# A change to a kernel

A Trainium2 kernel in raw Bass. Each change is traced through the code before it is run; then its result is given, and at the end why.

## The inputs

From the reference program:

~~~python
D_MODEL = 1024
BATCH = 1
SEQ = 2048
DEPTH = 1
DEC_BATCH = 8
DEC_SEQ = 8
PAST_LEN = 2048
PAGE_SIZE = 128
D_MIX = D_MODEL
D_A = D_MIX // 2
HEAD_DIM_A = 64
N_HEADS_A = D_A // HEAD_DIM_A
DILATED_CONFIGS = ((128, 1), (512, 4), (2048, 16))
WINDOW_MAX = 2048
ATTN_BLOCK = 128
ATTN_SCALE = HEAD_DIM_A ** -0.5
NUM_BUCKETS = 32
REL_MAX_DIST = 2048
D_B = D_MIX - D_A
N_HEADS_B = 4
HEAD_V_B = D_B // N_HEADS_B
EXPAND_B = 128
D_F = N_HEADS_B * EXPAND_B
GLA_CHUNK = 64
IN_WIDTHS = (D_A, D_A, D_A, D_A, D_F, D_F, D_B, D_B)
D_IN = sum(IN_WIDTHS)
IN_SPLITS = [int(s) for s in np.cumsum(IN_WIDTHS)[:-1]]
ALPHA = (2.0 * DEPTH) ** 0.25
BETA = (8.0 * DEPTH) ** -0.25
NORM_EPS = 1e-5
kernel_name = "hymba_dilated_hgrn2_deepnorm_step"
_drawn_inputs = setup_inputs
def setup_inputs(seed: int = 0) -> dict:
    key = jax.random.key(seed)
    ks = jax.random.split(key, 12)
    win_buf = min(WINDOW_MAX, PAST_LEN)
    x_prompt = jax.random.normal(ks[0], (BATCH, SEQ, D_MODEL), jnp.float32)
    x_sample = jax.random.normal(ks[1], (DEC_BATCH, DEC_SEQ, D_MODEL), jnp.float32)
    cache_k = jax.random.normal(ks[2], (DEPTH, DEC_BATCH, win_buf, N_HEADS_A, HEAD_DIM_A), jnp.float32)
    cache_v = jax.random.normal(ks[3], (DEPTH, DEC_BATCH, win_buf, N_HEADS_A, HEAD_DIM_A), jnp.float32) * BETA
    state_hgrn = jax.random.normal(ks[4], (DEPTH, DEC_BATCH, N_HEADS_B, EXPAND_B, HEAD_V_B), jnp.float32) * 0.5
    col_scale = jnp.ones((D_IN,), jnp.float32)
    col_scale = col_scale.at[2 * D_A:3 * D_A].set(BETA)
    col_scale = col_scale.at[4 * D_A + 2 * D_F:4 * D_A + 2 * D_F + D_B].set(BETA)
    w_in = jax.random.normal(ks[5], (DEPTH, D_MODEL, D_IN), jnp.float32) * (D_MODEL ** -0.5) * col_scale
    w_out = jax.random.normal(ks[6], (DEPTH, D_MIX, D_MODEL), jnp.float32) * (D_MIX ** -0.5) * BETA
    rel_bias = jax.random.normal(ks[7], (NUM_BUCKETS, N_HEADS_A), jnp.float32) * 0.5
    lb_param = jax.random.normal(ks[8], (DEPTH + 1, D_F), jnp.float32) * 0.5
    hgrn_norm_g = 1.0 + 0.05 * jax.random.normal(ks[9], (DEPTH, HEAD_V_B), jnp.float32)
    ln_g = 1.0 + 0.05 * jax.random.normal(ks[10], (DEPTH, D_MODEL), jnp.float32)
    ln_b = 0.02 * jax.random.normal(ks[11], (DEPTH, D_MODEL), jnp.float32)
    return {"x_prompt": x_prompt, "x_sample": x_sample, "cache_k": cache_k, "cache_v": cache_v,
            "state_hgrn": state_hgrn, "w_in": w_in, "w_out": w_out, "rel_bias": rel_bias,
            "lb_param": lb_param, "hgrn_norm_g": hgrn_norm_g, "ln_g": ln_g, "ln_b": ln_b}
def setup_inputs(seed=0):
    import zlib
    import numpy as np
    out = dict(_drawn_inputs(seed))
    spreads = {}
    factors = {'rel_bias': 8.0, 'hgrn_norm_g': 4.879, 'ln_b': 2.835}
    for name, (base, spread) in spreads.items():
        noise = np.random.default_rng([zlib.crc32(name.encode()), seed]).standard_normal(out[name].shape)
        drawn = base * np.exp(spread * noise) if base else spread * noise
        out[name] = __import__('jax').numpy.asarray(drawn.astype(out[name].dtype))
    for name, factor in factors.items():
        out[name] = (out[name] * factor).astype(out[name].dtype)
    return out
~~~

## The kernel

This version passes the check below. Parts that the changes do not touch are left out, as marked.

~~~python
from contextlib import ExitStack
import numpy as np
import concourse.bass as bass
from concourse import mybir
F32 = mybir.dt.float32
F32R = mybir.dt.float32r
I32 = mybir.dt.int32
ALU = mybir.AluOpType
ACT = mybir.ActivationFunctionType
AX = mybir.AxisListType.X
P = 128
D = 1024
KD = D // P
T = 2048
NB, NT = 8, 8
TS = NB * NT
TT = T + TS
HA, DA = 8, 64
WA = HA * DA
NG = HA // 2
HB, DB = 4, 128
WB = HB * DB
WIN = 2048
DILS = (1, 4, 16)
NC = len(DILS)
BAND = 128
WROWS = WIN // (2 * NT)
BUCKETS, MAX_DIST = 32, 2048
SCALE = DA ** -0.5
ALPHA = 2.0 ** 0.25
EPS = 1e-5
NEG = -1e30
NCT = 16
WN = 2048
OW = DA + 2
CH = 128
SEG = 512
# ... lines 38 to 41 left out
LB = 3 * BAND
XCOLS = 424
FIRST_COPIES = 11
LD = WIN + 2 * NT
# ... lines 46 to 81 left out
    def sb(name, shape, dt=F32, side="left"):
        return ctx.enter_context(nc.sbuf_tensor(name, shape, dt, side=side))
    def ps(name, shape):
        return ctx.enter_context(nc.psum_tensor(name, shape, F32))
    def sem(name):
        return ctx.enter_context(nc.semaphore(name))
    return sb, ps, sem
def natural_raw(spare):
    x, w = 2 * KD * P, KD * 512
    return (spare[:, 0:x].rearrange("p (u k n) -> p u k n", u=2, k=KD),
            spare[:, x:x + w].rearrange("p (k n) -> p k n", k=KD))
def shift_window(eng, win, n, copied):
    b, (keys, old_keys, values, old_values) = n // 2, win
    if n % 2:
        half = WIN // 2
        eng.dma_start(values[b, 0:half, :], old_values[b, NT:half + NT, :]).then_inc(copied, 16)
        eng.dma_start(values[b, half:WIN - NT, :], old_values[b, half + NT:WIN, :]).then_inc(copied, 16)
# ... lines 99 to 105 stand in the diff
    KP = KD // NPC
# ... lines 107 to 121 stand in the diff
        qk_hi, qk_lo = sem("qk_hi"), sem("qk_lo")
        part_free = [sem(f"part_free{m}") for m in range(3)]
        parts = spare[:, 0:3 * T].bitcast(F32R).rearrange("p (m t) -> p m t", m=3)
# ... lines 125 to 127 left out
        with nc.Block() as block:
            @block.sync
            def _(sp):
# ... lines 131 to 150 left out
                for m in range(3):
                    sp.wait_ge(part_free[m], 16 * len(range(m, 4 * NG, 3)))
                xraw_n, wraw_n = natural_raw(spare)
                sp.dma_start(xraw_n[:, 0, :, 0:TS], xT[:, :, T:TT]).then_inc(nx_landed[0], 16)
                for k in range(KD):
                    sp.dma_start(wraw_n[:, k], w_n[:, k, 0:512]).then_inc(nw_landed[k], 16)
# ... lines 157 to 164 stand in the diff
                for ct in range(2 * NG):
                    full = stage[:, ct % 2, 0:T]
# ... lines 167 to 201 left out
            def _(pe):
                with pe.Fori(0, NCT // 2) as i:
                    for u in range(2):
                        ct = 2 * i + u
                        pe.wait_ge(w_split, ct + 1)
                        for j, (c0, n) in enumerate(chunks):
                            pe.wait_ge(bank_free, NCH * ct + j + 1)
                            for k in range(KD):
                                if k % KP == 0:
                                    pe.wait_ge(x_split, NPC * j + k // KP + 1)
                                for a, (w, x) in enumerate(((whi, xhi), (whi, xlo), (wlo, xhi))):
                                    mm = pe.matmul(acc[:, j, 0:n], w[:, u, k], x[:, k, c0:c0 + n],
# ... lines 214 to 216 left out
            def _(act):
# ... lines 218 to 223 left out
                for ct in range(NCT):
                    u, func = ct % 2, ACT.Copy if ct < 8 else ACT.Silu if ct < 12 else ACT.Sigmoid
                    act.wait_ge(stage_free[u], 16 * (ct // 2 + 1))
                    if 2 <= ct < 2 * NG + 2:
                        act.wait_ge(qk_lo, ct - 1)
                    for j, (c0, n) in enumerate(chunks):
                        act.wait_ge(chunk_done, NCH * ct + j + 1)
                        nc.scalar.activation(stage[:, u, c0:c0 + n], acc[:, j, 0:n], func).then_inc(bank_free, 1)
# ... lines 232 to 238 stand in the diff
    FAR = WIN - 512
    NL, NH = WROWS * NT, (WIN - FAR) // 2
    NK = NL + NH + NT
    Q = 32
    ktiles = ([slice(r, NL, NT) for r in range(NT)] + [slice(NL + r * P, NL + (r + 1) * P) for r in range(NH // P)]
              + [slice(NL + NH, NK)])
    rows_of = [P] * (NT + NH // P) + [NT]
    NKT, NVL = len(ktiles), 2 + NH // P
    NLV = len(LEVELS)
    NV = NC * LB + LD
    parts = [(x, min(512, NV - x)) for x in range(0, NV, 512)]
    HG = 3
    DELTA = HG + 7
    FIRST, EACH = DELTA + 11, 5
    LAST = FIRST + EACH * (NB - 1)
# ... lines 254 to 261 left out
    with nc.cleanup_on_exit(), ExitStack() as ctx:
        sb, ps, _ = region(ctx, nc)
        sem = nc.alloc_semaphore
        whi, wlo = sb("nwhi", [P, KD, 2 * H], F32R), sb("nwlo", [P, KD, 2 * H], F32R)
        xraw, wraw = natural_raw(spare)
        xhi, xlo = sb("nxhi", [P, 2, KD, P], F32R), sb("nxlo", [P, 2, KD, P], F32R)
# ... lines 268 to 274 stand in the diff
            sem(f"b_{n}") for n in ("one", "landed", "product", "copied", "kept", "repeated"))
        h_landed, hv_landed, stored, chain, bounded, exped = (
            sem(f"s_{n}") for n in ("landed", "v_landed", "stored", "chain", "bounded", "exped"))
        fk_done, q1_done, widened, a_done, a_kept = (sem(f"s_{n}") for n in ("fk_done", "q1_done", "widened", "a_done", "a_kept"))
# ... lines 279 to 281 left out
        v_landed, const, bias_landed, zeroed, q_done, qk_done, min_done, nm_done = (
            sem(f"d_{n}") for n in ("v_landed", "const", "bias_landed", "zeroed", "q_done", "qk_done", "min_done", "nm_done"))
        e_done, r_done, t_done, pt_done, pv_done, o_done = (
            sem(f"d_{n}") for n in ("e_done", "r_done", "t_done", "pt_done", "pv_done", "o_done"))
        with ExitStack() as early:
            sb, _, _ = region(early, nc)
            lbp, lbs_ = sb("s_lbp", [P, 2, HB]), first["bounds"]
            masks = sb("s_masks", [TS, NLV + 1, TS], I32)
            rowm, h_ident = sb("s_rowm", [TS, NB]), sb("s_ident", [P, P])
            q, sg, v = sb("s_q", [P, HB, TS]), sb("s_sg", [P, HB, TS]), sb("s_v", [TS, WB])
            S0 = first["qg"][:, 0:NB * WB].rearrange("p (b h v) -> p b h v", b=NB, h=HB)
            khm = first["qg"][0:TS, NB * WB:2 * NB * WB].rearrange("p (b w) -> p b w", b=NB)
# ... lines 294 to 311 stand in the diff
        vec_dram = nc.dram_tensor("bias_vec", [HA, NV], F32, kind="Internal").ap()
        flat = lambda ap: ap.rearrange("p h t -> p (h t)")
        with nc.Block() as block:
            @block.sync
            def _(sp):
                def load_x(j):
                    n, u, t = rows(j), j % 2, tile_of(j) * P
                    if j >= 2:
                        sp.wait_ge(x_split, j - 1)
                    sp.dma_start(xraw[:, u, :, 0:n], a["xT"][:, :, t:t + n]).then_inc(x_landed[u], 16)
                def load_w(r, k):
                    if r >= 1:
                        sp.wait_ge(w_split, KD * (r - 1) + k + 1)
                    sp.dma_start(wraw[:, k], a["w_n"][:, k, r * H:(r + 1) * H]).then_inc(w_landed[k], 16)
                def store(j):
                    n, u, t, c = rows(j), j % 2, tile_of(j) * P, j // NTL * 2 * H
                    sp.wait_ge(evacuated, 2 * j + 2)
                    sp.dma_start(projN[t:t + n, c:c + 2 * H], stage[0:n, u]).then_inc(stage_free[u], 16)
# ... lines 330 to 337 stand in the diff
                    for h in range(HA):
                        r, c = Q * (h // 2) + NT * (h % 2), DA * (h % 2)
                        sp.dma_start(attn_s[s * NT:(s + 1) * NT, h * DA:(h + 1) * DA],
                                     out[r:r + NT, s % 2, c:c + DA]).then_inc(out_free[s % 2], 16)
                sp.dma_start(exp_sb[:], a["expand"]).then_inc(b_landed, 16)
                sp.wait_ge(b_one, 1)
# ... lines 344 to 356 stand in the diff
                                load_w(3, k)
                        store(j)
                    if n == 2:
                        sp.wait_ge(stage_free[0], 16)
                        sp.dma_start(v[:], projN[T:TT, WB:2 * WB]).then_inc(hv_landed, 16)
                    if n == HG:
                        sp.wait_ge(b_kept, 16)
# ... lines 364 to 374 left out
                    if n == LAST + 1:
                        sp.wait_ge(qk_done, NB)
                        for dst, src in ((first["lmask"], a["lmask"]), (first["dmask"], a["dmask"]), (first["ident"], a["ident"])):
                            sp.dma_start(dst[:], src).then_inc(first["const"], 16)
# ... lines 379 to 406 stand in the diff
                        pool.dma_start(kwin_s[b, c * P:(c + 1) * P, 1, WROWS - 1],
                                       projT[NG + c, :, T + b * NT:T + (b + 1) * NT]).then_inc(moved, 16)
                pool.wait_ge(stage_free[0], 16 * (NTL // 2 + 1))
                pool.wait_ge(stage_free[1], 16 * (NTL // 2))
                pool.dma_start(vwin_p, projN[0:T, 0:WA]).then_inc(v_out, 16)
# ... lines 412 to 417 stand in the diff
            def _(dve):
                tt = nc.vector.tensor_tensor
                def split_x(j):
                    n, u = rows(j), j % 2
                    dve.wait_ge(x_landed[u], 16 * (j // 2 + 1))
# ... lines 423 to 427 left out
                def split_w(r, k):
                    c = slice(r % 2 * H, (r % 2 + 1) * H)
                    dve.wait_ge(w_hi, KD * r + k + 1)
                    tt(wlo[:, k, c], wraw[:, k], whi[:, k, c].bitcast(F32), ALU.subtract).then_inc(w_split, 1)
                def keep(n):
                    dve.wait_ge(a_done, n + 1)
                    if n == 0:
                        dve.wait_ge(mems, 1)
                    else:
                        dve.wait_ge(a_kept, n)
# ... lines 438 to 444 stand in the diff
                    dve.wait_ge(exped, 1)
                    tt(lbs_[:, 0], lbp[:, 0], lbp[:, 1], ALU.add).then_inc(chain, 1)
                    dve.wait_ge(chain, 3)
                    nc.vector.reciprocal(lbs_[:, 0], lbs_[:, 0]).then_inc(chain, 1)
                    dve.wait_ge(chain, 4)
                    tt(lbs_[:, 1], lbp[:, 0], lbs_[:, 0], ALU.mult).then_inc(chain, 1)
# ... lines 451 to 569 left out
            def _(act):
# ... lines 571 to 581 left out
                def round_w(r, k):
                    c = slice(r % 2 * H, (r % 2 + 1) * H)
                    act.wait_ge(w_landed[k], 16 * (r + 1))
                    nc.scalar.activation(whi[:, k, c], wraw[:, k], ACT.Copy).then_inc(w_hi, 1)
# ... lines 586 to 593 left out
                def decays():
                    act.wait_ge(chain, 2)
                    nc.scalar.activation(lbp[:], lbp[:], ACT.Exp).then_inc(exped, 1)
                    act.wait_ge(bounded, 1)
                    for h in range(HB):
                        nc.scalar.activation(kd[:, h], sg[:, h], ACT.Identity, bias=lbs_[:, 2, h:h + 1], scale=lbs_[:, 3, h:h + 1])
                        ins = nc.scalar.activation(fd[:, h], sg[:, h], ACT.Identity, bias=lbs_[:, 1, h:h + 1], scale=lbs_[:, 2, h:h + 1])
                    ins.then_inc(fk_done, 1)
                def turn(s, first, last):
                    for t0, t1 in ((0, 4), (4, 8)) if first else ((8, NKT - 1), (NKT - 1, NKT)):
                        w, c = rows_of[t0], (t0 % 4) * P
                        ins = nc.scalar.activation(probT[0:w, t0:t1].rearrange("p a r -> p (a r)"),
                                                   t_ps[0:w, t0 // 4 % 2, c:c + (t1 - t0) * P], ACT.Copy)
                    ins.then_inc(pt_done, 1)
                for r in range(2):
                    for k in range(KD):
                        round_w(r, k)
                for n in range(NGR):
                    evacuate(n)
# ... lines 613 to 621 stand in the diff
                        act.wait_ge(kt_done, 1)
                        nc.scalar.activation(khn[:], kt_ps, ACT.Copy).then_inc(khn_done, 1)
                    if n == DELTA - 1:
# ... lines 625 to 638 left out
                    if c == 0:
# ... lines 640 to 642 left out
                        nc.scalar.activation(prob[:], prob[:], ACT.Exp, bias=nm[:], scale=-1.0, accum_out=den[:]).then_inc(e_done, 1)
                    if c == 2:
                        act.wait_ge(t_done, 2 * s + 1)
                        act.wait_ge(pv_done, s)
                        turn(s, True, False)
# ... lines 648 to 653 stand in the diff
                    j, g = divmod(n, 2)
                    u, m, r = j % 2, rows(j), 2 * (j // NTL) + g
                    if g == 0:
                        pe.wait_ge(x_split, j + 1)
                    if n >= 2:
                        pe.wait_ge(evacuated, n - 1)
                    for k in range(KD):
                        if j % NTL == 0:
                            pe.wait_ge(w_split, KD * r + k + 1)
                        for b, (x, w) in enumerate(((xhi, whi), (xhi, wlo), (xlo, whi))):
                            mm = pe.matmul(acc[0:m, n % 2], x[:, u, k, 0:m], w[:, k, g * H:(g + 1) * H],
                                           start=(k == 0 and b == 0), stop=(k == KD - 1 and b == 2))
                    mm.then_inc(group_done, 1)
                def level(n):
# ... lines 668 to 670 left out
                    elif n == 1:
                        pe.wait_ge(q1_done, 1)
# ... lines 673 to 675 left out
                    for h in range(HB):
                        mm = pe.matmul(a_ps[n % 2][:, h], kd[:, h], (q if n == 0 else qd)[:, h], start=True, stop=True)
                    mm.then_inc(a_done, 1)
# ... lines 679 to 685 stand in the diff
                            pe.matmul(o, qem[:, s, h], S0[:, s, h], start=(s == 0), stop=False)
                        mm = pe.matmul(o, at[:, h], v[:, h * DB:(h + 1) * DB], start=False, stop=True)
                    mm.then_inc(ho_done, 1)
                def delta(s):
# ... lines 690 to 692 left out
                    for h in range(HB):
                        mm = pe.matmul(ds_ps[:, s % 2, h * DB:(h + 1) * DB], khm[:, s, h * DB:(h + 1) * DB],
                                       v[:, h * DB:(h + 1) * DB], start=True, stop=True)
                    mm.then_inc(ds_done, 1)
                def scores(s):
# ... lines 698 to 705 left out
                    for n, c, w, keys in ((0, 0, 512, lambda g: klow[:, u, g, 0:512]), (1, 0, 512, lambda g: klow[:, u, g, 512:NL]),
                                          (2, 0, NH, lambda g: khigh[:, u, g]), (2, NH, NT, lambda g: ks[:, g, s * NT:(s + 1) * NT])):
                        for g in range(NG):
                            mm = pe.matmul(s_ps[g * Q:(g + 1) * Q, n, c:c + w], qb[:, g, s], keys(g), start=True, stop=True)
# ... lines 710 to 764 left out
    u, t0 = s % 2, s * SEG
# ... lines 766 to 771 left out
def load_bias(sp, rep_p, bias_u, g, landed):
    L = HA * NC * LB
# ... lines 774 to 785 left out
def hgrn_prompt(nc, projT, projN, o_b, state_out, first, win, copied, split_qk, rep_p, ident_d, keep):
    NG2 = HB // 2
    ND = 2 * NG2
    NL = len(PLEVELS)
    NA = ND + NL * NG2
    NU = NL * NG2
    with ExitStack() as ctx:
        sb, ps, sem = region(ctx, nc)
# ... lines 794 to 811 stand in the diff
        TURN, DELTA, OUT = (0, 1, 2, 3), (4, 6, 8, 10), (5, 7, 9, 11)
        with nc.Block() as block:
            @block.sync
            def _(sp):
# ... lines 816 to 825 stand in the diff
                def store(s):
                    u, t0 = s % 2, s * SEG
                    sp.wait_ge(o_out, NCK * (s + 1))
                    sp.dma_start(o_b[t0:t0 + SEG, :].rearrange("(c p) v -> p c v", p=P), ost[:, u]).then_inc(ost_free[u], 16)
# ... lines 830 to 843 left out
            def _(act):
                def decays(s):
                    u = s % 2
                    act.wait_ge(qk_landed[u], 32 * (s // 2 + 1))
                    if s >= 2:
# ... lines 849 to 859 stand in the diff
                        act.wait_ge(t_done, NCK * s + c + 1)
                        if s >= 2:
                            act.wait_ge(ds_done, NCK * (s - 2) + c + 1)
                            act.wait_ge(keep["ms_done"], NCK * (s - 2) + c + 1)
                        nc.scalar.activation(khn[:, u, c], t_ps[:], ACT.Copy).then_inc(khn_done, 1)
                    if s >= 2:
                        act.wait_ge(ost_free[u], 16 * (s // 2))
                    for c in range(NCK):
# ... lines 868 to 871 left out
                        act.wait_ge(ds_done, n + 1)
                        for h in range(HB):
# ... lines 874 to 881 stand in the diff
                        decays(s + 2)
                    for n in range(FIRST_COPIES + 2 * s, min(FIRST_COPIES + 2 * s + 2, 2 * NB)):
                        shift_window(act, win, n, copied)
            @block.gpsimd
            def _(pool):
                nc.gpsimd.memset(at[:], 0.0).then_inc(zeroed, 1)
                load_pair(pool, split_qk, keep["plain"][0], 0, 0, keep["pair_landed"][0])
            @block.vector
            def _(dve):
                tt = nc.vector.tensor_tensor
                nc.vector.memset(S[:, 0], 0.0).then_inc(s_done, 1)
# ... lines 893 to 908 stand in the diff
                    qv, kv, fv = (pair(x, u, g, h) for x in (qd, kd, fd))
                    nb = 2 * SEG // (2 * h)
                    tt(qv[:, :, 1], qv[:, :, 1], fv[:, :, 0, h - 1:h].to_broadcast([P, nb, h]), ALU.mult)
                    tt(kv[:, :, 0], kv[:, :, 0], fv[:, :, 1, h - 1:h].to_broadcast([P, nb, h]), ALU.mult).then_inc(k_upd, 1)
                    dve.wait_ge(k_upd, NU * s + NG2 * n + g + 1)
                    tt(fv[:, :, 1, h - 1], fv[:, :, 1, h - 1], fv[:, :, 0, h - 1], ALU.mult).then_inc(upd_done, 1)
                def keep(s, j):
# ... lines 916 to 929 left out
                    nc.vector.copy_predicated(dst, m, src).then_inc(mask_done, 1)
                def advance(s, c):
                    u, i = s % 2, NCK * s + c
                    dve.wait_ge(ds_done, i + 1)
                    dve.wait_ge(s_done, i + 1)
                    if i >= 1:
# ... lines 936 to 942 stand in the diff
                    first_products(s)
                    for j in range(NA):
                        dve.wait_ge(a_done, NA * s + j + 1)
# ... lines 946 to 955 left out
            def _(pe):
                def score(s, j):
                    u, i = s % 2, NA * s + j
                    if i >= 3:
                        pe.wait_ge(mask_done, i - 2)
                    if j < ND:
                        g, x = divmod(j, 2)
# ... lines 963 to 969 stand in the diff
                    n, g = divmod(j - ND, NG2)
                    pe.wait_ge(q1_done, NG2 * s + g + 1) if n == 0 else pe.wait_ge(upd_done, NU * s + NG2 * (n - 1) + g + 1)
                    for a in range(2 * NCK):
                        c, h = a // 2, 2 * g + a % 2
# ... lines 974 to 980 stand in the diff
                    pe.wait_ge(upd_done, NU * (s + 1))
# ... lines 982 to 988 stand in the diff
                    pe.wait_ge(khn_done, i + 1)
                    pe.wait_ge(v_landed[u], 16 * (s // 2 + 1))
                    if i >= 2:
                        pe.wait_ge(s_done, i)
                    for h in range(HB):
                        cols = slice(h * DB, (h + 1) * DB)
                        mm = pe.matmul(s_ps[:, i % 2, cols], khn[:, u, c, cols], v[:, u, c, cols], start=True, stop=True)
                    mm.then_inc(ds_done, 1)
                def read_out(s, c):
# ... lines 998 to 1002 left out
                    for h in range(HB):
                        cols = slice(h * DB, (h + 1) * DB)
                        pe.matmul(o_ps[:, i % 2, cols], qd[:, u, h, c * CH:(c + 1) * CH], S[:, i % 2, h], start=True, stop=False)
                        mm = pe.matmul(o_ps[:, i % 2, cols], at[:, u, h // 2, 2 * c + h % 2], v[:, u, c, cols], start=False, stop=True)
                    mm.then_inc(o_done, 1)
# ... lines 1008 to 1014 stand in the diff
                            if j in TURN:
                                turn_keys(s - 1, TURN.index(j))
# ... lines 1017 to 1025 left out
def attention_prompt(nc, split_qk, projN, rep_p, w_o, attn_s, o_b, norm_g, partials, keep):
    NBK = T // P
# ... lines 1028 to 1051 left out
        sb, ps, sem = region(ctx, nc)
        plain, ident, bias, v = keep["plain"], keep["ident"], keep["bias"], keep["v"]
        stage = sb("a_stage", [P, NC, NBK, 2, OW])
        v.append(sb("a_v1", [P, NC, NBK, P]))
        prob = sb("a_prob", [P, 4, 2, 2 * P])
        probT = sb("a_probT", [P, 3, 4, P])
# ... lines 1058 to 1060 left out
        s_ps, t_ps, o_ps = ps("a_s_ps", [P, 3, 512]), ps("a_t_ps", [P, 3, 512]), ps("a_o_ps", [P, 2, 512])
        landed = keep["v_landed"]
        stage_free = keep["stage_free"]
        w_landed, w_hi, w_lo = keep["w_landed"], keep["w_hi"], keep["w_lo"]
        s_done, p_done, p_turn, e_done = (sem(f"a_{n}") for n in ("s_done", "p_done", "p_turn", "e_done"))
        t_done, pt_done, pv_done, o_out = (sem(f"a_{n}") for n in ("t_done", "pt_done", "pv_done", "o_out"))
        pair_landed, bias_landed, const = keep["pair_landed"], keep["bias_landed"], keep["const"]
# ... lines 1068 to 1256 left out
def merge_and_project(nc, x_all, partials, projN, o_b, ln_g, ln_b, y, copied, keep):
    NTL = T // P
    H = 512
# ... lines 1260 to 1262 left out
    with ExitStack() as ctx:
        sb, ps, sem = region(ctx, nc)
        ident, first = keep["ident"], keep["first"]
# ... lines 1266 to 1277 left out
        t_ps, z_ps = ps("m_t_ps", [P, 2, 2, H]), ps("m_z_ps", [P, 2, 2, H])
        const = sem("m_const")
        landed, x_landed = ([sem(f"m_{n}{u}") for u in range(3)] for n in ("landed", "x_landed"))
# ... lines 1281 to 1297 left out
        with nc.Block() as block:
# ... lines 1299 to 1305 left out
                def load_x(p):
                    n, r0 = rows_in[p], row0_of[p]
                    sp.dma_start(xt[0:n, p % 3], x_all[r0:r0 + n, :]).then_inc(x_landed[p % 3], 16)
# ... lines 1309 to 1517 left out
            def _(pe):
# ... lines 1519 to 1528 left out
                def project(p):
# ... lines 1530 to 1533 left out
                    for k in range(KD):
# ... lines 1535 to 1539 left out
                        for a, (m, ww) in enumerate(((mhi, whi), (mhi, wlo), (mlo, whi))):
                            for g in range(2):
                                mm = pe.matmul(z_ps[0:n, w, g], m[:, w, k, 0:n], ww[:, g * H:(g + 1) * H],
# ... lines 1543 to 1547 left out
def build(nc, a, o):
    dram = lambda name, shape: nc.dram_tensor(name, shape, F32, kind="Internal").ap()
    projT = dram("projT", [NCT, P, TT])
    projN = dram("projN", [TT, WN])
    split_qk = nc.dram_tensor("split_qk", [2 * NG, 2, P, T], F32R, kind="Internal").ap()
    win = (o["kwin_s"], a["cache_kT"], o["vwin_s"], a["cache_v"])
    rep_p, rep_d = dram("rep_p", [P, HA, NC * LB]), dram("rep_d", [NT, HA, LD])
    o_b = dram("o_b", [TT, WB])
    attn_s = dram("attn_s", [TS, WA])
    partials = dram("partials", [NC, T, HA, OW])
# ... lines 1558 to 1566 stand in the diff
        right = region(whole, nc)[0]
        for n in ("ms", "rs", "half"):
            keep[n] = right(f"k_{n}", [P, T // P, HB], side="right")
        with ExitStack() as ctx:
# ... lines 1571 to 1584 stand in the diff
            keep["plain"], keep["v"], keep["bias"] = [plain0], [v0], [bias0]
            hgrn_prompt(nc, projT, projN, o_b, o["hgrn_p"], first, win, copied, split_qk, rep_p, a["ident"], keep)
        plain1, sorted1 = right("a_plain1", [P, 3, T], F32R, side="right"), right("a_sorted1", [P, 3, T], F32R, side="right")
# ... lines 1588 to 1625 left out
    ins = {k[3:]: nc.dram_tensor(k, v.shape, mybir.dt.from_np(v.dtype), kind="ExternalInput").ap()
           for k, v in arrays.items()}
# ... lines 1628 to 1636 left out
~~~

## The check

Each version is built for the chip and then run in the instruction-level simulator with its race detector on. The run must end, and the outputs must be finite and agree with the reference within bounds. A version can fail by a data race, a semaphore race, a deadlock, NaN or inf, wrong values, a read of memory that it has not written, or a refusal by the build. The simulator fills memory that was never written with NaN and refuses most reads of bytes that still belong to an earlier tile. The race detector takes semaphore waits and drains, with what follows from them, as order. Queue order serves between TensorE's matmuls and transposes, except in the row-tile case below; on another engine it does not order a compute instruction's write after an earlier compute instruction's read, whatever the distance. It also counts as data races, when nothing orders them, two engines on one PSUM bank and 32-partition quadrant, reads included; two matmuls from different row tiles of one tiling mode into one bank and quadrant; and two Pool instructions in which different Q7 cores both read or both write the same 16 partitions, the cores being counted from each operand's start partition. A wait on an engine's compute instruction covers its earlier compute instructions. Most reads of SBUF or PSUM bytes last written under another tensor's name are refused, padding included.

## Change 1, to the kernel above

~~~diff
--- before.py
+++ after.py
@@ -99,7 +99,7 @@
     else:
         eng.dma_start(keys[b, :, 0], old_keys[b, :, 1]).then_inc(copied, 16)
         eng.dma_start(keys[b, :, 1, 0:WROWS - 1], old_keys[b, :, 0, 1:WROWS]).then_inc(copied, 16)
-def project_transposed(nc, xT, w_t, projT, split_qk, win, copied, spare, w_n, nw_landed, nx_landed):
+def project_transposed(nc, xT, w_t, projT, split_qk, win, copied, spare, w_n, nw_landed, nx_landed, stage_free):
     CW = XCOLS
     NCH = -(-TT // CW)
     NPC = 4
@@ -107,15 +107,14 @@
     chunks = [(j * CW, min(CW, TT - j * CW)) for j in range(NCH)]
     with ExitStack() as ctx:
         sb, ps, sem = region(ctx, nc)
+        stage = sb("stage", [P, 2, TT])
         xhi, xlo = sb("xhi", [P, KD, TT], F32R), sb("xlo", [P, KD, TT], F32R)
         xraw = spare[:].rearrange("p (u n) -> p u n", u=2)
         wraw = sb("wraw", [P, 2, KD, P])
         whi, wlo = sb("whi", [P, 2, KD, P], F32R), sb("wlo", [P, 2, KD, P], F32R)
-        stage = sb("stage", [P, 2, TT])
         acc = ps("acc", [P, NCH, 512])
         w_landed = [sem(f"w_landed{u}") for u in range(2)]
         x_landed = [sem(f"x_landed{m}") for m in range(2 * NPC)]
-        stage_free = [sem(f"stage_free{u}") for u in range(2)]
         w_hi, w_split = sem("w_hi"), sem("w_split")
         x_hi, x_split = sem("x_hi"), sem("x_split")
         chunk_done, bank_free = sem("chunk_done"), sem("bank_free")
@@ -157,8 +156,6 @@
                 sp.dma_start(xraw_n[:, 1], xT[:, :, 0:P]).then_inc(nx_landed[1], 16)
                 for u in range(2):
                     store(NCT - 2 + u, u, 0)
-                for u in range(2):
-                    sp.wait_ge(stage_free[u], 16 * (NCT // 2 + 1))
             @block.gpsimd
             def _(pool):
                 pool.wait_ge(x_split, NPC * NCH)
@@ -232,7 +229,7 @@
                         if j == 0 and ct < FIRST_COPIES:
                             shift_window(act, win, ct, copied)
 def project_natural(nc, a, projT, projN, kwin_p, vwin_p, kwin_s, vwin_s, rep_p, rep_d, o_b, attn_s, state_out,
-                    spare, w_landed, x_landed, first):
+                    spare, w_landed, x_landed, first, stored_t):
     NTL = T // P + 1
     NPASS, H = 2, 512
     NGR = 2 * NTL * NPASS
@@ -268,7 +265,7 @@
         stage = sb("nstage", [P, 2, 2 * H])
         acc = ps("nacc", [P, 2, 512])
         bank = ps("sample_banks", [P, 6, 512])
-        stage_free = [sem(f"nstage_free{u}") for u in range(2)]
+        stage_free = first["stage_free"]
         w_hi, w_split, x_hi, x_split = sem("nw_hi"), sem("nw_split"), sem("nx_hi"), sem("nx_split")
         group_done, evacuated, moved, v_out = sem("group_done"), sem("evacuated"), sem("moved"), sem("v_out")
         b_one, b_landed, b_product, b_copied, b_kept, b_repeated = (
@@ -294,18 +291,17 @@
             kd, fd, qd = (sb(f"s_{n}", [P, HB, TS]) for n in ("kd", "fd", "qd"))
             at, khn = sb("s_at", [TS, HB, TS]), sb("s_khn", [TS, WB])
             qem, host = sb("s_qem", [P, NB, HB, TS]), sb("s_ost", [TS, WB])
-            table, exp_sb, vec = sb("table", [BUCKETS + 1, HA]), sb("expand_sb", [BUCKETS + 1, NV]), sb("vec", [HA, NV])
+            table, exp_sb = sb("table", [BUCKETS + 1, HA]), sb("expand_sb", [BUCKETS + 1, NV])
+            vec = first["kf"][0:HA].rearrange("p a h t -> p (a h t)")[:, 0:NV]
         sb, _, _ = region(ctx, nc)
-        vlow, vhigh = sb("d_vlow", [P, NT, WA]), sb("d_vhigh", [P, NH // P, WA])
-        vn, prob = sb("d_vn", [NT, WA]), sb("d_prob", [P, NK])
+        vlow, vhigh = first["kf"][:].rearrange("p a h t -> p (a h t)").rearrange("p (r d) -> p r d", d=WA), sb("d_vhigh", [P, NH // P, WA])
+        prob, khigh = sb("d_prob", [P, NK]), sb("d_khigh", [P, 2, NG, NH])
+        vn, out, probT = sb("d_vn", [NT, WA]), sb("d_out", [P, 2, P]), sb("d_probT", [P, NKT, P])
         bias, ident = sb("d_bias", [P, WIN + NT]), sb("d_ident", [P, P])
         qs, ks = sb("d_qs", [P, NG, TS]), sb("d_ks", [P, NG, TS])
         qb = sb("d_qb", [P, NG, NB, Q])
         klow = first["qg"][:].rearrange("p (u g l) -> p u g l", u=2, g=NG)
-        khigh = sb("d_khigh", [P, 2, NG, NH])
-        probT = sb("d_probT", [P, NKT, P])
         mn, nm, den = sb("d_mn", [P, 4]), sb("d_nm", [P, 1]), sb("d_den", [P, 1])
-        out = sb("d_out", [P, 2, P])
         a_ps = [bank[0:TS, 3 + b, 0:HB * TS].rearrange("p (h t) -> p h t", h=HB) for b in range(2)]
         kt_ps, ho_ps, ds_ps = bank[0:TS, 2], bank[0:TS, 5], bank[:, 0:2]
         s_ps, t_ps, o_ps = bank[:, 0:3], bank[:, 3:5], bank[:, 5, 0:P]
@@ -330,8 +326,7 @@
                 def load_recurrence():
                     for dst, src in ((lbp[:], a["lbT"]), (masks[:], a["smask"]), (rowm[:], a["rowm"]),
                                      (h_ident[:], a["ident"]), (q[:], projT[8:12, :, T:TT].rearrange("h p t -> p h t")),
-                                     (sg[:], projT[12:16, :, T:TT].rearrange("h p t -> p h t")),
-                                     (S0[:], a["state"].rearrange("b h k v -> k b h v"))):
+                                     (sg[:], projT[12:16, :, T:TT].rearrange("h p t -> p h t"))):
                         sp.dma_start(dst, src).then_inc(h_landed, 16)
                 def store_attention(s):
                     sp.wait_ge(o_done, s + 1)
@@ -344,13 +339,19 @@
                 sp.dma_start(table[0:BUCKETS, :], a["rel_bias"]).then_inc(b_landed, 16)
                 for k in range(KD):
                     load_w(1, k)
+                load_x(2)
+                for u in range(2):
+                    sp.wait_ge(stored_t[u], 16 * (NCT // 2 + 1))
                 load_recurrence()
-                for k in range(KD):
-                    load_w(2, k)
                 for n in range(NGR):
                     j = n // 2
+                    if n == HG + 1:
+                        sp.dma_start(S0[:], a["state"].rearrange("b h k v -> k b h v")).then_inc(hv_landed, 16)
+                    if n == 12:
+                        for k in range(KD):
+                            load_w(2, k)
                     if n % 2:
-                        if j + 2 < NTL * NPASS:
+                        if 2 < j + 2 < NTL * NPASS:
                             load_x(j + 2)
                         if j == NTL - 1:
                             for k in range(KD):
@@ -379,28 +380,31 @@
                         for b in range(2):
                             load_segment(sp, projT, b, first["q"], first["sg"], first["qk_landed"])
                 for u in range(2):
-                    sp.wait_ge(stage_free[u], 16 * NTL)
+                    sp.wait_ge(stage_free[u], 16 * (NTL - 1))
                     sp.wait_ge(out_free[u], 16 * HA * NB // 2)
             @block.gpsimd
             def _(pool):
                 nc.gpsimd.memset(at[:], 0.0).then_inc(mems, 1)
                 nc.gpsimd.memset(qem[:], 0.0).then_inc(mems, 1)
                 pool.wait_ge(b_copied, len(parts))
-                pool.dma_start(vec_dram, vec[:]).then_inc(b_kept, 16)
+                pool.dma_start(vec_dram, vec).then_inc(b_kept, 16)
                 pool.wait_ge(b_kept, 16)
                 L = NC * LB
                 pool.dma_start(rep_d, bass.AP(tensor=vec_dram.tensor, offset=L, ap=[[0, NT], [NV, HA], [1, LD]])
                                ).then_inc(b_repeated, 16)
-                pool.dma_start(rep_p, bass.AP(tensor=vec_dram.tensor, offset=0, ap=[[0, P], [NV, HA], [1, L]])
-                               ).then_inc(b_repeated, 16)
                 nc.gpsimd.memset(qb[:], 0.0).then_inc(zeroed, 1)
                 nc.gpsimd.memset(bias[:], 0.0).then_inc(zeroed, 1)
                 pool.wait_ge(zeroed, 2)
-                pool.wait_ge(b_repeated, 32)
+                pool.wait_ge(b_repeated, 16)
                 for h in range(HA):
                     r = Q * (h // 2) + NT * (h % 2)
                     src = bass.AP(tensor=rep_d.tensor, offset=h * LD + NT - 1, ap=[[HA * LD - 1, NT], [1, WIN + NT]])
                     pool.dma_start(bias[r:r + NT, :], src).then_inc(bias_landed, 16)
+                pool.wait_ge(x_split, 8)
+                pool.dma_start(rep_p, bass.AP(tensor=vec_dram.tensor, offset=0, ap=[[0, P], [NV, HA], [1, L]])
+                               ).then_inc(b_repeated, 16)
+                for u in range(2):
+                    pool.wait_ge(stored_t[u], 16 * (NCT // 2 + 1))
                 for c in range(NG):
                     pool.dma_start(kwin_p[c], projT[NG + c, :, 0:T]).then_inc(moved, 16)
                     for b in range(NB):
@@ -412,6 +416,7 @@
                 for b in range(NB):
                     pool.dma_start(vwin_s[b, WIN - NT:WIN, :],
                                    projN[T + b * NT:T + (b + 1) * NT, 0:WA]).then_inc(v_out, 16)
+                pool.wait_ge(b_repeated, 32)
                 pool.wait_ge(moved, 16 * NG * (NB + 1))
                 pool.wait_ge(v_out, 16 * (NB + 1))
             @block.vector
@@ -438,7 +443,7 @@
                     m = masks[:, NLV if n == 0 else LEVELS.index(1 << (n - 1))]
                     nc.vector.copy_predicated(at[:], m.unsqueeze(1).to_broadcast([TS, HB, TS]), a_ps[n % 2]).then_inc(a_kept, 1)
                 def bounds():
-                    dve.wait_ge(h_landed, 16 * 7)
+                    dve.wait_ge(h_landed, 16 * 6)
                     tt(lbs_[:, 0], lbp[:, 0], lbp[:, 1], ALU.max).then_inc(chain, 1)
                     dve.wait_ge(chain, 1)
                     tt(lbp[:], lbp[:], lbs_[:, 0:1].to_broadcast([P, 2, HB]), ALU.subtract).then_inc(chain, 1)
@@ -613,9 +618,6 @@
                     if n == 2 * NTL - 2:
                         for k in range(KD):
                             round_w(2, k)
-                    if n == 2 * NTL - 1:
-                        for k in range(KD):
-                            round_w(3, k)
                     if n == HG - 1:
                         decays()
                     if n == HG + NLV:
@@ -648,6 +650,19 @@
                     if c == 3:
                         act.wait_ge(t_done, 2 * s + 2)
                         turn(s, False, True)
+                    if n == 2 * NTL - 1:
+                        for k in range(KD):
+                            round_w(3, k)
+                    if LAST + EACH <= n < LAST + EACH + HB:
+                        h, (kd0, fd0) = n - LAST - EACH, (first["kf"][:, 0], first["kf"][:, 1])
+                        if h == 0:
+                            act.wait_ge(first["qk_landed"][0], 32)
+                            act.wait_ge(pv_done, NB)
+                        lb, oml, noml = (lbs_[:, m, h:h + 1] for m in (1, 2, 3))
+                        nc.scalar.activation(kd0[:, h], first["sg"][:, 0, h], ACT.Identity, bias=oml, scale=noml
+                                             ).then_inc(first["kd_done"], 1)
+                        nc.scalar.activation(fd0[:, h], first["sg"][:, 0, h], ACT.Identity, bias=lb, scale=oml
+                                             ).then_inc(first["fk_done"], 1)
             @block.tensor
             def _(pe):
                 def group(n):
@@ -679,7 +694,7 @@
                 def read_out():
                     pe.wait_ge(qem_done, 1)
                     pe.wait_ge(a_kept, NLV + 1)
-                    pe.wait_ge(hv_landed, 16)
+                    pe.wait_ge(hv_landed, 32)
                     for h in range(HB):
                         o = ho_ps[:, h * DB:(h + 1) * DB]
                         for s in range(NB):
@@ -794,18 +809,19 @@
         lb, oml, noml = (first["bounds"][:, n] for n in (1, 2, 3))
         lmask, dmask, ident, q, sg = (first[n] for n in ("lmask", "dmask", "ident", "q", "sg"))
         v = sb("v3", [P, 2, NCK, WB])
-        qd, kd, fd = (sb(n, [P, 2, HB, SEG]) for n in ("qd", "kd", "fd"))
+        qd, later = sb("qd", [P, 2, HB, SEG]), sb("kf1", [P, 2, HB, SEG])
+        S = sb("S", [P, 2, HB, DB])
+        kd, fd = ([first["kf"][:, m], later[:, m]] for m in range(2))
         at = sb("at", [P, 2, NG2, NCK * 2, CH])
         khn = sb("khn", [P, 2, NCK, WB])
-        S = sb("S", [P, 2, HB, DB])
         ost = sb("ost", [P, 2, NCK, WB])
         a_ps = ps("a_ps", [P, 3, 512])
         t_ps, o_ps, s_ps = ps("t_ps", [P, 512]), ps("o_ps", [P, 2, 512]), ps("s_ps", [P, 2, 512])
         qk_landed, const = first["qk_landed"], first["const"]
         v_landed = [sem(f"h_v_landed{u}") for u in range(2)]
         ost_free, state_kept = keep["ost_free"], keep["state_kept"]
-        zeroed, kd_done = sem("h_zeroed"), sem("h_kd_done")
-        fk_done, q1_done, a_done, upd_done, mask_done = (sem(f"h_{n}") for n in ("fk_done", "q1_done", "a_done", "upd_done", "mask_done"))
+        zeroed, kd_done, fk_done = sem("h_zeroed"), first["kd_done"], first["fk_done"]
+        q1_done, a_done, upd_done, mask_done = (sem(f"h_{n}") for n in ("q1_done", "a_done", "upd_done", "mask_done"))
         k_upd = sem("h_k_upd")
         t_done, khn_done, ds_done, s_done, o_done, o_out = (
             sem(f"h_{n}") for n in ("t_done", "khn_done", "ds_done", "s_done", "o_done", "o_out"))
@@ -816,10 +832,12 @@
                 def load(s):
                     u, t0 = s % 2, s * SEG
                     if s >= 2:
-                        sp.wait_ge(fk_done, s - 1)
+                        sp.wait_ge(fk_done, HB * (s - 1))
                         sp.wait_ge(q1_done, NG2 * (s - 1))
                         sp.wait_ge(a_done, NA * (s - 2) + ND)
                         load_segment(sp, projT, s, q, sg, qk_landed)
+                        for m in range(2):
+                            sp.wait_ge(first["stage_free"][m], 16 * (T // P + 1))
                         sp.wait_ge(o_done, NCK * (s - 1))
                     sp.dma_start(v[:, u], projN[t0:t0 + SEG, WB:2 * WB].rearrange("(c p) v -> p c v", p=P)
                                  ).then_inc(v_landed[u], 16)
@@ -849,11 +867,11 @@
                         act.wait_ge(s_done, NCK * (s - 1) + 1)
                         act.wait_ge(t_done, NCK * (s - 1))
                     for h in range(HB):
-                        ins = nc.scalar.activation(kd[:, u, h], sg[:, u, h], ACT.Identity, bias=oml[:, h:h + 1], scale=noml[:, h:h + 1])
-                    ins.then_inc(kd_done, 1)
+                        ins = nc.scalar.activation(kd[u][:, h], sg[:, u, h], ACT.Identity, bias=oml[:, h:h + 1], scale=noml[:, h:h + 1])
+                    ins.then_inc(kd_done, HB)
                     for h in range(HB):
-                        ins = nc.scalar.activation(fd[:, u, h], sg[:, u, h], ACT.Identity, bias=lb[:, h:h + 1], scale=oml[:, h:h + 1])
-                    ins.then_inc(fk_done, 1)
+                        ins = nc.scalar.activation(fd[u][:, h], sg[:, u, h], ACT.Identity, bias=lb[:, h:h + 1], scale=oml[:, h:h + 1])
+                    ins.then_inc(fk_done, HB)
                 def outputs(s):
                     u = s % 2
                     for c in range(NCK):
@@ -874,8 +892,9 @@
                             ins = nc.scalar.activation(khn[:, u, c, h * DB:(h + 1) * DB], ost[:, u, c, h * DB:(h + 1) * DB], ACT.Square,
                                                        scale=DB ** -0.5, accum_out=keep["ms"][:, n, h:h + 1])
                         ins.then_inc(keep["ms_done"], 1)
-                decays(0)
                 decays(1)
+                for u in range(2):
+                    act.wait_ge(first["stage_free"][u], 16 * (T // P + 1))
                 for s in range(NSEG):
                     outputs(s)
                     if s + 2 < NSEG:
@@ -893,16 +912,16 @@
                 dve.wait_ge(zeroed, 1)
                 dve.wait_ge(const, 16 * 3)
                 def pair(tile, u, g, h):
-                    return tile[:, u, 2 * g:2 * g + 2].rearrange("p h t -> p (h t)").rearrange("p (n two j) -> p n two j", two=2, j=h)
+                    return (tile[u] if isinstance(tile, list) else tile[:, u])[:, 2 * g:2 * g + 2].rearrange("p h t -> p (h t)").rearrange("p (n two j) -> p n two j", two=2, j=h)
                 def first_products(s):
                     u = s % 2
                     dve.wait_ge(qk_landed[u], 32 * (s // 2 + 1))
-                    dve.wait_ge(fk_done, s + 1)
+                    dve.wait_ge(fk_done, HB * (s + 1))
                     if s >= 2:
                         dve.wait_ge(o_done, NCK * (s - 1))
                     for g in range(NG2):
                         c = slice(2 * g, 2 * g + 2)
-                        tt(qd[:, u, c], q[:, u, c], fd[:, u, c], ALU.mult).then_inc(q1_done, 1)
+                        tt(qd[:, u, c], q[:, u, c], fd[u][:, c], ALU.mult).then_inc(q1_done, 1)
                 def widen(s, n, g):
                     u, h = s % 2, PLEVELS[n]
                     dve.wait_ge(q1_done, NG2 * s + g + 1) if n == 0 else dve.wait_ge(upd_done, NU * s + NG2 * (n - 1) + g + 1)
@@ -936,7 +955,7 @@
                         dve.wait_ge(o_done, i)
                     for h in range(HB):
                         ins = nc.vector.scalar_tensor_tensor(
-                            S[:, (i + 1) % 2, h], S[:, i % 2, h], fd[:, u, h, (c + 1) * CH - 1:(c + 1) * CH],
+                            S[:, (i + 1) % 2, h], S[:, i % 2, h], fd[u][:, h, (c + 1) * CH - 1:(c + 1) * CH],
                             s_ps[:, i % 2, h * DB:(h + 1) * DB], ALU.mult, ALU.add)
                     ins.then_inc(s_done, 1)
                 for s in range(NSEG):
@@ -963,7 +982,7 @@
                         for a in range(4):
                             c, h = 2 * x + a // 2, 2 * g + a % 2
                             t0 = c * CH
-                            mm = pe.matmul(a_ps[:, i % 3, a * CH:(a + 1) * CH], kd[:, u, h, t0:t0 + CH], q[:, u, h, t0:t0 + CH],
+                            mm = pe.matmul(a_ps[:, i % 3, a * CH:(a + 1) * CH], kd[u][:, h, t0:t0 + CH], q[:, u, h, t0:t0 + CH],
                                            start=True, stop=True)
                         mm.then_inc(a_done, 1)
                         return
@@ -974,7 +993,7 @@
                         t0, w = c * CH, PLEVELS[n]
                         late = qd[:, u, h, t0:t0 + CH].rearrange("p (n two j) -> p n two j", two=2, j=w)[:, :, 1, :]
                         mm = pe.matmul(a_ps[:, i % 3, a * CH // 2:(a + 1) * CH // 2].rearrange("p (n j) -> p n j", j=w),
-                                       kd[:, u, h, t0:t0 + CH], late, start=True, stop=True)
+                                       kd[u][:, h, t0:t0 + CH], late, start=True, stop=True)
                     mm.then_inc(a_done, 1)
                 def turn_keys(s, c):
                     u, i = s % 2, NCK * s + c
@@ -982,7 +1001,7 @@
                     if i >= 1:
                         pe.wait_ge(khn_done, i)
                     for h in range(HB):
-                        mm = pe.transpose(t_ps[:, h * P:(h + 1) * P], kd[:, u, h, c * CH:(c + 1) * CH], ident[:])
+                        mm = pe.transpose(t_ps[:, h * P:(h + 1) * P], kd[u][:, h, c * CH:(c + 1) * CH], ident[:])
                     mm.then_inc(t_done, 1)
                 def delta(s, c):
                     u, i = s % 2, NCK * s + c
@@ -1008,7 +1027,7 @@
                 pe.wait_ge(const, 16 * 3)
                 for s in range(NSEG):
                     pe.wait_ge(qk_landed[s % 2], 32 * (s // 2 + 1))
-                    pe.wait_ge(kd_done, s + 1)
+                    pe.wait_ge(kd_done, HB * (s + 1))
                     for j in range(NA):
                         score(s, j)
                         if s >= 1:
@@ -1558,9 +1577,11 @@
     with ExitStack() as whole:
         _, _, sem = region(whole, nc)
         copied = sem("win_copied")
+        stored_t = [sem(f"stage_free{u}") for u in range(2)]
         w_landed = [sem(f"nw_landed{k}") for k in range(KD)]
         x_landed = [sem(f"nx_landed{u}") for u in range(2)]
-        first = {"const": sem("h_const"), "qk_landed": [sem(f"h_qk_landed{u}") for u in range(2)]}
+        first = {"const": sem("h_const"), "kd_done": sem("h_kd_done"), "fk_done": sem("h_fk_done"),
+                 "stage_free": [sem(f"nstage_free{u}") for u in range(2)], "qk_landed": [sem(f"h_qk_landed{u}") for u in range(2)]}
         keep = {n: sem(f"k_{n}") for n in ("state_kept", "const", "ms_done", "rs_done", "half_set", "first_landed", "w_hi", "w_lo")}
         for n, m in (("ost_free", 2), ("pair_landed", 2), ("bias_landed", 2), ("v_landed", 2), ("w_landed", 2), ("stage_free", NC)):
             keep[n] = [sem(f"k_{n}{u}") for u in range(m)]
@@ -1571,14 +1592,16 @@
             sb, _, _ = region(ctx, nc)
             with ExitStack() as early:
                 spare = region(early, nc)[0]("spare", [P, 2 * KD * XCOLS], side="right")
-                project_transposed(nc, a["xT"], a["w_t"], projT, split_qk, win, copied, spare, a["w_n"], w_landed, x_landed)
+                project_transposed(nc, a["xT"], a["w_t"], projT, split_qk, win, copied, spare, a["w_n"], w_landed, x_landed,
+                                   stored_t)
                 first["bounds"] = sb("bounds", [P, 4, HB])
                 first["lmask"], first["dmask"] = sb("lmask", [P, len(PLEVELS), CH // 2], I32), sb("dmask", [P, CH], I32)
+                first["kf"] = sb("kf", [P, 2, HB, SEG])
                 first["ident"], first["qg"] = sb("ident3", [P, P]), sb("qg", [P, 4 * HB * SEG])
                 halves = first["qg"][:].rearrange("p (a u h t) -> p a u h t", a=2, u=2, h=HB)
                 first["q"], first["sg"] = halves[:, 0], halves[:, 1]
                 project_natural(nc, a, projT, projN, o["kwin_p"], o["vwin_p"], o["kwin_s"], o["vwin_s"], rep_p, rep_d, o_b,
-                                attn_s, o["hgrn_s"], spare, w_landed, x_landed, first)
+                                attn_s, o["hgrn_s"], spare, w_landed, x_landed, first, stored_t)
             plain0, v0 = right("a_plain0", [P, 3, T], F32R, side="right"), right("a_v0", [P, NC, T // P, P], side="right")
             bias0 = right("a_bias0", [P, 2, NC, 2 * P], side="right")
             keep["ident"] = right("a_ident", [P, P], side="right")
~~~

### Trace

1. Hunks in order.
- `project_transposed` takes `stage_free` (= `stored_t`) from `build`; `stage` is allocated first; the closing `wait_ge(stage_free[u], 16 * 9)` goes.
- `project_natural` takes `stored_t`; `stage_free` becomes `first["stage_free"]`.
- `vec` ([0:8], 0:NV) and `vlow` become views of the new `first["kf"]`; the `d_` tiles are reordered.
- `S0` leaves `load_recurrence`, is loaded at `n == HG + 1` onto `hv_landed`; `h_landed` wait 16·6, `hv_landed` wait 32.
- SP: `load_x(2)` early, `stored_t` waits, `load_w(2)` at n = 12; final `stage_free` wait 16·(NTL−1).
- Pool: `rep_p` later, behind `x_split` ≥ 8; `stored_t` waits; `b_repeated` 16 then 32.
- ACT: `round_w(3)` moves down the body; `decays(0)` of the prompt moves into this phase, writing `kf`.
- `hgrn_prompt`: `kd`, `fd` become lists over `kf` and `kf1`; `kd_done`, `fk_done` count in HB; new `stage_free` waits on SP and ACT.
- `build`: new semaphores and `kf`.

2. Numbers. NTL = 17, NGR = 68, HG = 3, DELTA = 10, FIRST = 21, LAST = 56. NV = 3·384 + 2064 = 3216, within `kf`'s 4096 floats. `vlow` is 4096/512 = 8 rows = NT. The new decays run at n = 61..64, inside the loop. `stage_free[u]` gets 17 stores, 272.

3. Removed closing wait of the first phase. The last two stores read `stage` (2·2112·4 = 16896 B) and write `projT[14..15]`; they may still be in flight in the next phase. `stage` now lies first on the left side, and after it is freed `bounds` (64 B), `lmask`, `dmask` (512 B), `kf` (16384 B) follow in the same place. These exceed 16896 B together, so `ident3` and `qg` lie above `stage`. Readers of `projT` include `load_recurrence` and the pool's `kwin_p` copies, both now behind `wait_ge(stored_t[u], 144)`. Masks load at n = 57, later on SP. `bounds` is written after `h_landed` ≥ 96, whose DMAs follow the `stored_t` wait. That leaves `kf`.

4. Does `vec` land on `stage` bytes before the stores finish? The offset of `kf` is 64 + 256·len(PLEVELS) + 512 B. With CH = 128 and halving levels this is about 2.3 KiB, so `vec` spans roughly bytes 2.3K..15.2K of partitions 0-7, across `stage[:, 0]` (0..8448) and `stage[:, 1]` (8448..16896). The stores read columns of both halves. The copies that write `vec` raise `b_copied` and follow `b_product`, which follows `b_landed`. On SP the `exp_sb` and `table` loads that raise `b_landed` are issued before `wait_ge(stored_t[u], ...)`, so that chain does not pass through that wait. The lines that write `vec` and their place in the engine's stream are left out.

5. Position of those writes, from printed lines. SP waits `b_kept` ≥ 16 at n == 3. The PSUM for the bias product must be part of `bank`, shared with the recurrence banks whose work begins around n = 3. The pool waits `b_copied` ≥ 7, near its start. If the copies come after `bounds()` (DVE) or `decays()` (ACT, n == 2), the order to `stored_t` follows through `h_landed`. If they come at n = 0 or 1, the `stored_t` wait does not order them: `group(0)` needs only `x_split` 1 and `w_split` up to 8, landed from the first phase; `w_split` for r = 1 comes from `load_w(1, k)`, issued before the `stored_t` wait. The diff adds no `stored_t` wait on DVE, ACT or PE. The order through that wait therefore depends on unseen lines; moving `stage` under `kf` and the bounds tiles matches the chain through `h_landed`, but this cannot be confirmed.

6. `vec` then `vlow`, same tensor name. The pool DMA reads `vec` and raises `b_kept`. Earlier `vlow` was allocated after `early` closed and so overlaid those tiles; `if n == HG: sp.wait_ge(b_kept, 16)` precedes the left-out loads. Any SP load of `vlow` after n = 3 is behind that wait. The reordering changes which `d_` tile overlays which `s_` tile: `vhigh`, `prob`, `khigh` now start on `lbp`, masks, `q`, `sg`, `v`, `kd`, where `vlow` (16 KiB) lay before. `bias` and `qb`, set by early pool memsets, must lie above the early tiles or be set after the readers of those they overlay. Early: about 0.03 + 2 + 0.5 + 1 + 1 + 2 + 3 + 1 + 2 + 8 + 2 + 12.9 ≈ 35.5 KiB. Before `bias`: NH = 256, NK = 1024 + 256 + 8 = 1288; `vhigh` 4096, `prob` 5152, `khigh` 8192, `vn` 2048, `out` 1024, `probT` 11·512 = 5632: 26144 B. So `bias` (8224 B) spans 26144..34368 of the region. Early in bytes with NLV = 3: 32 + 1024 + 32 + 512 + 1024 + 1024 + 2048 + 3072 + 1024 + 2048 + 8192 + 2048 = 22080; `table` 32; `exp_sb` 22112..34976. `bias` overlays only `exp_sb`; its memset follows `b_copied` ≥ 7 and `b_kept`, after every product has read `exp_sb`. `qb` starts at 36928, above. `host` ends at 22080, clear of `bias`.

7. `S0` and `hv_landed`. `v` loads at n = 2, `S0` at n = 4, each 16. `read_out` waits 32, met only by both. `delta(s)` reads `v`; its waits are left out, and DELTA follows `read_out` plausibly on PE. A surviving wait of 16 would be ambiguous; none is printed. `S0` is in `qg`, above `stage`, over first-phase `xhi`, whose PE readers finished in that block. `h_landed`: six DMAs, 96.

8. `load_x`: 0 and 1 from phase one, 2 early behind `x_split` ≥ 1, then j + 2 = 3..33. `load_w(2, k)` at n = 12 waits `w_split` 8 + k + 1, long met. `round_w(3)` at n = 33 still follows `evacuate(33)`; the attention step for n = 33 is s = 2, c = 2, waiting `t_done` 5, ahead of group 34's need for `w_split` 17.. and group 35's 25..; PE issues that transpose around n = 33, before group 35.

9. Moved decays. At n = 61 ACT waits `qk_landed[0]` ≥ 32 (loaded at n = 57) and `pv_done` ≥ 8, closing the PE reads of `vlow`. Counts: four single increments give 4; `decays(1)` gives 8, then 12, 16; waits at 4, 8, 12, 16 sit on whole steps. PE issues the last PV near n = 60, without needing `evacuate(62)`.

10. Final `stage_free` wait 256 leaves stores 32 and 33 in flight, reading `nstage` and writing `projN`. `nstage` sits 48 KiB (`whi` 32 + `wlo` 32 + `xhi` 8 + `xlo` 8 = 80 KiB, corrected) above `qg`, at 80..88 KiB. In `hgrn_prompt`: `v3` 0..16, `qd` 16..32, `kf1` 32..48, `S` 48..52, `at` 52..68, `khn` 68..84, `ost` 84..100. Only `khn` and `ost` overlay it; both are written by ACT in `outputs`, behind the new wait at 272. Pass 0 stores hold columns 0:1024, so `v` loads of `WB:2*WB` are covered by 256. Store 32 or 33 writes columns 1024:2048, read in later phases, after ACT's and SP's 272 waits.

11. Weighing. Counts, overlays and shapes close on printed lines. The riskiest access is the write of `vec` over freed `stage` bytes; `sp.wait_ge(stored_t[u], 16 * (NCT // 2 + 1))` would order it through `h_landed` if the write came after `bounds()`, and the writer's position is unseen. `b_landed` is raised ahead of that wait and `b_kept` is needed by n = 3, which leaves a possible race, not a shown one. The forecast is a pass with modest confidence.

Verdict before the run: it passes the check (chance of passing: 52 in 100).

### Result

The version passed the check. It also gave the right result on a Trainium2 chip.

## Why change 1 passed

A near version failed with a data race:

~~~text
RaceCondition: Single-core race (core 0)
WRITE(S) without proper synchronization with prior op READ(nstage) that updates nstage_free0 to 272, but this WRITE only waited on nstage_free0 >= 256. The prior op is SDMA packets on HWDGE queue of SP (qSPDynamicHW) engines 0,1,2,3,4,5,6,7,8,9,10,11,12,13,14,15 (#236 on engine 0).
Prior Instruction I-1228 :  SP DMACopy wait:S[evacuated]>=66 out=[dt.float32@projN_set+3933184:[[2048, 128], [1, 1024]]] in=[dt.float32@nstage_set:[[2048, 128], [1, 1024]]] queue=qSPDynamicHW mode=Copy oob_is_err=True cce_op=AluOpType.bypass single_packet=False ant_dge_precooked=True  update:S[nstage_free0]+=16
[cut]
~~~

From that version to this one:

~~~diff
--- before.py
+++ after.py
@@ -811,8 +811,8 @@
         v = sb("v3", [P, 2, NCK, WB])
         qd, later = sb("qd", [P, 2, HB, SEG]), sb("kf1", [P, 2, HB, SEG])
+        S = sb("S", [P, 2, HB, DB])
         kd, fd = ([first["kf"][:, m], later[:, m]] for m in range(2))
         at = sb("at", [P, 2, NG2, NCK * 2, CH])
         khn = sb("khn", [P, 2, NCK, WB])
-        S = sb("S", [P, 2, HB, DB])
         ost = sb("ost", [P, 2, NCK, WB])
         a_ps = ps("a_ps", [P, 3, 512])
~~~

The weak place is SP's closing wait in `project_natural`, now `16 * (NTL - 1)` = 256. Stores 32 and 33 may still read `nstage` when `hgrn_prompt` reuses its bytes. Before the change, `16 * NTL` = 272 covered them.

`nstage` lies 80..88 KiB above `qg` (`nwhi` 32, `nwlo` 32, `nxhi` 8, `nxlo` 8), and slot 0 is 80..84.

In the near version, taking NCK = 4, `v3`, `qd`, `kf1`, `at` and `khn` fill 0..80, so `S` sits at 80..84, exactly slot 0. The message matches: `evacuated` >= 66 is store 32, and offset 3933184 is row 1920, column 1024. The write is likely `nc.vector.memset(S[:, 0], 0.0)`, VectorE's first printed instruction in `hgrn_prompt`, with no `stage_free` wait.

Allocating `S` directly after `kf1` puts it at 48..52, over `nwlo`. Only `khn` (68..84) and `ost` (84..100) then overlay `nstage`. `khn` is written in `outputs`, after `act.wait_ge(first["stage_free"][u], 16 * (T // P + 1))`. The writer of `ost` is left out and is likely behind the same wait.

The rule comes from the message: a compute engine's write over a DMA's source must be ordered after that DMA's read, as by that DMA's own increment. The Trainium skill, "DMA: Bandwidth & Descriptors", agrees that the completion semaphore is the ordering a kernel author has. Within one ring, a later packet's write also comes after an earlier packet's read.

The trace in hindsight. The first sum in step 6, about 35.5 KiB, is too high: it counts the masks as 2 KiB where NLV = 3 gives 1 KiB, and the step's later count of 34976 B replaces it. Step 10 decided it: it placed `S` at 48..52, clear of `nstage`, and closed `khn` and `ost` with the 272 wait. It did not name the VectorE memset that makes this placement necessary. Step 11 ranked `vec` over `stage` as the riskiest access instead. With this change the closing wait no longer covers that access; the pass shows the detector found it ordered, and the ordering lines stay unseen. The pass also settles the `hv_landed` doubt of step 7 for the simulator.

Steps 4, 5 and 7 rested on left-out lines. Step 6 guessed NLV = 3, steps 8 and 9 guessed TensorE's issue points, and step 10 assumed NCK = 4 and that ScalarE writes `ost`.

To carry over. When a phase's closing wait is lowered so that stores stay in flight, add up the next phase's allocations in bytes to see which tiles overlay the staging buffer. Then check that each such tile's first writer, early memsets included, is ordered after the stores, as by the full store count; a DMA whose overlapping packets follow the stores' packets in the same rings needs no such wait.
